# A change to a kernel

A Trainium2 kernel in raw Bass. Each change is traced through the code before it is run; then its result is given, and at the end why.

## The inputs

From the reference program:

~~~python
D_MODEL = 1024
BATCH = 1
SEQ = 512
DEPTH = 1
POOL_WINDOWS = (2, 4, 8, 16)
POOL_GROUPS = len(POOL_WINDOWS)
POOL_WIDTH = D_MODEL
POOL_GROUP = POOL_WIDTH // POOL_GROUPS
SGU_CHUNK = 128
SGU_WIDTH = D_MODEL
SGU_HEADS = 8
SGU_HEAD_DIM = SGU_WIDTH // SGU_HEADS
N_BRANCHES = 2
IN_WIDTH = POOL_WIDTH + 2 * SGU_WIDTH + N_BRANCHES * D_MODEL
D_FF = 2816
CONV_WIDTH = 3
PLE_DIM = 256
EPS = 1e-6
DEPTH_2 = 2
N_MIXERS = 2
A_HEADS = 16
A_KV_HEADS = 2
A_HEAD_DIM = 64
WINDOW = 128
BLOCK = 128
NUM_BUCKETS = 32
MAX_DISTANCE = 128
B_HEADS = 16
Q_LORA = 256
KV_LORA = 128
QK_NOPE = 64
QK_ROPE = 32
V_DIM = 64
ROPE_BASE = 10000.0
NEG = -1e30
N_A_LAYERS = (DEPTH_2 + 1) // 2
N_B_LAYERS = DEPTH_2 // 2
A_IN_COLS = (A_HEADS + 2 * A_KV_HEADS) * A_HEAD_DIM
B_IN_COLS = Q_LORA + KV_LORA + QK_ROPE
_drawn_inputs = setup_inputs
def setup_inputs(seed=0):
    out = dict(first_inputs(seed))
    for name, value in second_inputs(seed + 1).items():
        if name != "x":
            out[name + "_2"] = value
    return out
def setup_inputs(seed=0):
    import zlib
    import numpy as np
    out = dict(_drawn_inputs(seed))
    spreads = {}
    factors = {'sgu_norm': 8.0,
     'b_spatial': 3.188,
     'conv_b': 3.411,
     'ple_norm': 6.614,
     'a_q_gain_2': 6.822,
     'a_k_gain_2': 6.367,
     'a_sinks_2': 3.137,
     'b_q_norm_2': 8.0,
     'b_kv_norm_2': 5.158,
     'b_q_gain_2': 8.0,
     'b_k_gain_2': 7.998}
    for name, (base, spread) in spreads.items():
        noise = np.random.default_rng([zlib.crc32(name.encode()), seed]).standard_normal(out[name].shape)
        drawn = base * np.exp(spread * noise) if base else spread * noise
        out[name] = __import__('jax').numpy.asarray(drawn.astype(out[name].dtype))
    for name, factor in factors.items():
        out[name] = (out[name] * factor).astype(out[name].dtype)
    return out
~~~

## The kernel

This version passes the check below. Parts that the changes do not touch are left out, as marked.

~~~python
import math
from contextlib import ExitStack
import numpy as np
import concourse.bass as bass
from concourse import mybir
F32 = mybir.dt.float32
F32R = mybir.dt.float32r
BF16 = mybir.dt.bfloat16
I32 = mybir.dt.int32
ALU = mybir.AluOpType
ACT = mybir.ActivationFunctionType
AX = mybir.AxisListType
T, D, DFF = 512, 1024, 2816
# ... lines 14 to 26 left out
        self.events, self.vacant, self.latest, self.final = {}, {}, {}, False
    def at(self, name):
        if name in self.events:
            return self.events[name]
        assert not self.final, name
        return None, 0
# ... lines 33 to 40 left out
    def up(self, *names, free=None):
        self.n += self.step
        event = (self.sem, self.n)
        if not self.table.final:
            for name in names:
                assert name not in self.table.events, name
                self.table.events[name] = event
            for name in free if isinstance(free, list) else [free] if free else []:
                self.table.vacant.setdefault(name, []).append(event)
        self.table.latest[self.engine] = event
        return self.sem, self.step
# ... lines 52 to 54 left out
    def wait_ge(self, sem, value):
        if value and self.known.get(sem.name, 0) < value:
            self.known[sem.name] = value
            self.e.wait_ge(sem, value)
# ... lines 59 to 65 left out
        self.slots, self.home, self.before = list(slots), home, before
        self.holder, self.i = [None] * len(slots), -1
    def take(self, name):
        assert name not in self.home, name
        self.i = (self.i + 1) % len(self.slots)
        self.home[name], self.before[name] = self.slots[self.i], self.holder[self.i]
        self.holder[self.i] = name
        return name
# ... lines 74 to 88 left out
def weight_tiles(a):
    tiles = []
    def square(src, k, c0, w=256):
        return [(0, k, w, src[:, c0:c0 + w])]
    def rows4(src, i):
        return [(0, 2, 1024, src[256 * i:256 * i + 256, :])]
    def ffn(tag, wa, wb, off, wd):
        for h, (c0, n) in enumerate(THIRDS):
            for j in range(n // 2):
# ... lines 98 to 104 stand in the diff
    for i in range(2):
        tiles.append(("ga", i, square(win, 8, 3072 + 256 * i)))
    tiles.append(("wpool", 0, [(0, 8, 256, a["w_pool"][0].rearrange("g c d -> (g c) d"))]))
    for i in range(4):
        if i > 1:
            tiles.append(("ga", i, square(win, 8, 3072 + 256 * i)))
        tiles.append(("wa", i, square(a["w_branch_a"][0], 8, 256 * i)))
    for i in range(4):
        tiles.append(("v", i, square(win, 8, 2048 + 256 * i)))
    for i in range(4):
        tiles.append(("u", i, square(win, 8, 1024 + 256 * i)))
    for i in range(4):
        tiles.append(("gb", i, square(win, 8, 4096 + 256 * i)))
        tiles.append(("wb", i, square(a["w_branch_b"][0], 8, 256 * i)))
    for i in range(4):
        tiles.append(("wo", i, square(a["w_out"][0], 8, 256 * i)))
# ... lines 121 to 138 left out
        for half in range(2):
# ... lines 140 to 143 left out
def order(tiles):
    steps, home, before = [], {}, {}
    banks, tmps = Ring(range(8), home, before), Ring(range(3), home, before)
    NW = len(tiles)
    now = {"load": 0, "split": 0, "use": 0, "low": "dve", "R": None, "h": None, "norm": None}
    xv, pv, pfree = [0] * 8, [0] * 16, [None] * 16
    todo, extras = [], []
    def do(*step):
        steps.append(step)
# ... lines 153 to 172 left out
        for _ in range(n):
# ... lines 174 to 177 left out
    def pkeys():
        return [("p", q, pv[q]) for q in range(16)]
    def dense(names, n, K, src, vi=0, base=0, kw=0, scaled=False, wide=False, ring=None, frees=None):
# ... lines 181 to 206 left out
    def h_pair(c, gname, base=0):
# ... lines 208 to 227 left out
        todo[steps_at[0]], todo[steps_at[1]] = first, second
    def norm_begin_twice(nver, R):
# ... lines 230 to 239 left out
        def third():
            tmps.take(("t_diag1", nver))
            banks.take(("b_spread1", nver))
            for c in range(8):
                xv[c] += 1
            do("norm2_x", nver, list(xv))
        todo[:] = [lambda: None, first, second, lambda: None, lambda: None, third]
    def norm_begin_rows(nver):
        do("mark", ("norm", nver))
        now["norm"] = nver
        def first():
            banks.take(("b_cols", nver))
            do("norm_rows", nver)
        todo[:] = [first]
# ... lines 254 to 259 stand in the diff
                    extra(4)
                ba, bb = ([(tag + x, h, j, c) for c in range(2)] for x in "ab")
                apart = kind == "conv" and j == n // 2 - 1
                na = next_tile(tag + "a", (h, j), 1 if begins else 2)
                dense(ba, na, 8, "H", scaled=not begins, wide=begins)
                do("used", na)
                if begins:
# ... lines 267 to 269 left out
                    do("used", nb)
                    scale(ba)
                for c in range(2):
                    t = tmps.take(("t_a", tag, h, j, c))
                    if kind == "conv":
                        do("conv", ba[c], t, c0 + 2 * j + c)
# ... lines 276 to 280 left out
                if not begins:
                    nb = next_tile(tag + "b", (h, j), 1 if apart else 2)
                    if not apart:
                        dense(bb, nb, 8, "H", scaled=True)
                        do("used", nb)
                for c in range(2):
                    t = ("t_a", tag, h, j, c)
                    if apart:
                        dense([bb[c]], nb, 8, "H", kw=c, scaled=True)
                        if c:
                            do("used", nb)
                    if kind == "conv":
                        u = tmps.take(("t_b", tag, h, j, c))
                        do("conv", bb[c], u, 22 + c0 + 2 * j + c)
                        do("glu_conv", t, u)
                    else:
                        do("glu", t, bb[c])
                    pair_p(base + 2 * j + c, "tmp", t, ("glu", t))
            if h == 2:
                h_new(tag + "_after")
# ... lines 301 to 325 stand in the diff
            do("keep_warm", ("b_xin", c), 24 if c == 0 else 28)
        do("x_in", c)
    do("consts")
    do("gains_load")
    do("x_load", 0)
    load()
# ... lines 332 to 412 left out
    banks.i = -1
# ... lines 414 to 417 left out
        for half in range(2):
# ... lines 419 to 424 left out
    for half in range(2):
# ... lines 426 to 475 left out
        extras.append(lambda h=h: do("fill", h))
# ... lines 477 to 535 left out
        extras.append(lambda ch=ch: do("bias_compare", ch))
# ... lines 537 to 550 left out
    attend_a_order(steps, banks, tmps, next_tile, norm_step, hkeys, pv, xv, h_new, h_pair, stats, add_x, do, dense)
    now["low"] = "dve"
    p_free("a_done", range(16))
    extras.append(lambda: do("trig"))
    extras.append(lambda: do("tables"))
    norm_begin("s1", "RF")
    ffn("s1", "glu", "s2", "ffn_norm1_2", 8)
    norm_begin("s2", "RF")
    ffn("s2", "glu", "b", "mix_norm_2", 8)
    norm_begin_rows("b")
    now["low"] = "pool"
    attend_b_order(banks, tmps, next_tile, norm_step, hkeys, h_new, h_pair, stats, add_x, do)
    now["low"] = "dve"
# ... lines 564 to 570 stand in the diff
    held = {}
    def run(n):
        for j, c in units[:n]:
            base = bases[j % len(bases)]
            if c == 0:
                held[j] = next_tile(name, j, 1)
            b = ring.take((name, j, c))
            do("dense", b, held[j], 0, 2, src, keys(), base, c, None)
            norm_step()
            add_x(c, b, 1.0)
            for x in [c - 1] * (j == 3 and c > 0) + [c] * (j == 3 and c == 7):
                if after:
                    after(x)
                if x < late:
                    sums(x)
            if c == 7:
                do("used", held[j])
        del units[:n]
# ... lines 589 to 592 left out
    for half in range(2):
# ... lines 594 to 610 left out
            do("used", tile[g])
# ... lines 612 to 648 left out
    banks.i = banks.holder.index(("a_kt", 1))
# ... lines 650 to 720 left out
            do("used", tile[g // 2])
# ... lines 722 to 733 left out
        do("b_out", b, tile["out"], i, c)
# ... lines 735 to 739 left out
            do("used", tile["out"])
# ... lines 741 to 776 left out
        for part in range(3) if i < 16 else ():
# ... lines 778 to 822 left out
def build(nc, a, out, ctx):
# ... lines 824 to 827 left out
    at, maybe = table.at, table.maybe
    def signal(engine, name, step=1):
        return Signal(table, engine, ctx.enter_context(nc.semaphore(name)), step)
    tiles = weight_tiles(a)
    NW = len(tiles)
    steps, home, before = order(tiles)
    X = sb("X", [128, 8, T])
    Hh, Hl = sb("Hh", [128, 8, T], F32R), sb("Hl", [128, 8, T], F32R)
    Ph, Pl = sb("Ph", [128, 16, T], F32R), sb("Pl", [128, 16, T], F32R)
    M = sb("M", [128, 8, T])
    RAW = sb("RAW", [128, 2, 2048])
    Wh, Wl = sb("Wh", [128, 3, 2048], F32R), sb("Wl", [128, 3, 2048], F32R)
    NT = 4
    TMP = sb("TMP", [128, NT, 528])
    Z = sb("Z", [128, 2048])
    WS = sb("WS", [128, 2, T], F32R)
    ident, ones = sb("ident", [128, 128]), sb("ones", [128, 128])
# ... lines 845 to 870 left out
    bank_full = signal("pe", "s_bank_full")
    w_hi, pair_hi, act_out = signal("act", "s_w_hi"), signal("act", "s_pair_hi"), signal("act", "s_act_out")
    w_lo, pair_lo, dve_out = signal("dve", "s_w_lo"), signal("dve", "s_pair_lo"), signal("dve", "s_dve_out")
    x_new = signal("dve", "s_x_new")
    w_lo_pool, pool_out = signal("pool", "s_w_lo_pool"), signal("pool", "s_pool_out")
    landed = {n: signal("dma", "d_" + n, 16) for n in (
# ... lines 877 to 879 left out
    def bank(name):
        return BANK[home[name]][:, :]
# ... lines 882 to 917 left out
    GU = 32
# ... lines 919 to 928 left out
    SEG = [(0, 128), (128, 384), (384, 640), (640, 896)]
    TURNED = [((0, 0), (0, 1), (1, 1), (1, 2)), ((2, 2), (2, 3), (3, 3))]
    SPAN = [(0, 0, 0, 256, 0), (1, 0, 256, 256, 128), (2, 1, 0, 256, 256), (3, 1, 256, 128, 384)]
# ... lines 932 to 951 left out
    PT = [[[pflat(W, 1536 + 1280 * y + z0, 1536 + 1280 * y + z1) for W in (Ph, Pl)]
           for z0, z1 in ((0, 512), (512, 1024), (1024, 1280))] for y in range(2)]
    vB = [[pflat(W, 4096 + 768 * x, 4864 + 768 * x).rearrange("p (n w) -> p n w", n=4) for W in (Ph, Pl)]
          for x in range(4)]
    OB = [(Hh[:, c, :], Hl[:, c, :]) for c in range(4)] + [(Ph[:, q, :], Pl[:, q, :]) for q in (14, 15, 0, 1)]
    PARTS_B = [[(3, 0)], [(2, 0), (0, 384)], [(1, 0)]]
    TURNED_B = [[(0, 0), (0, 1), (0, 2), (0, 3)], [(1, 1), (1, 2), (1, 3), (3, 3)], [(2, 2), (2, 3)]]
    SPAN_B = [(0, 0, 512), (1, 0, 384), (2, 0, 256), (1, 384, 128)]
    EB = [{3: Z[:, 0:512], 2: Z[:, 512:896], 0: Z[:, 896:1024], 1: Z[:, 1024:1280]},
          {3: M[:, 6, :], 2: Z[:, 1280:1664], 0: Z[:, 1664:1792], 1: Z[:, 1792:2048]},
          {3: TMP[:, home["t_e", 3], 16:528], 2: TMP[:, home["t_e", 2], 16:400], 0: M[:, 7, 256:384], 1: M[:, 7, 0:256]}]
    sc_b = 96 ** -0.5
# ... lines 964 to 969 stand in the diff
    def size(n):
        return max(o + k * w for o, k, w, _ in tiles[n][2])
    def halves(n):
        z = size(n)
        return (0, z // 2), (z // 2, z)
    def act_pair(src):
        return (Ph, Pl) if src == "P" else (Hh, Hl)
    def pe_program(pe):
        mm, turn = pe.e.matmul, pe.e.transpose
        def mm3(o, lh, ll, rh, rl, start, stop):
            mm(o, ll, rh, start=start, stop=False)
            mm(o, lh, rl, start=False, stop=False)
            return mm(o, lh, rh, start=False, stop=stop)
        def vacant(name):
            for event in vacated(name):
                pe.wait_ge(*event)
            return bank(name)
        def four(o, src, part=128):
            for n in range(4):
                last = turn(o[0:part, 128 * n:128 * n + 128], src(n), ident[:, :])
            return last
        def project(o, W, c0, w, blocks, stride, K, src, keys):
            for q, b in enumerate(blocks):
                for k in range(K):
                    pe.wait_ge(*at(keys[k]))
                    last = mm3(o[:, stride * q:stride * q + w], src[0][:, k, 128 * b:128 * b + 128],
# ... lines 996 to 998 left out
        for kind, *s in steps:
# ... lines 1000 to 1005 left out
            elif kind == "gains":
                o = vacant(("b_gains",))
                pe.wait_ge(*at("ident"))
                pe.wait_ge(*at("par0"))
                turn(o[:, 0:8], stage[0:8, 0:128], ident[0:8, 0:8]).then_inc(*bank_full.up(("b_gains",)))
            elif kind == "params":
                o = vacant(("b_par",))
                pe.wait_ge(*at("ident"))
# ... lines 1014 to 1016 left out
                ins.then_inc(*bank_full.up(("b_par",)))
            elif kind == "keep_warm":
                name, n = s
                o = vacant(name)
                pe.wait_ge(*at("ident"))
# ... lines 1022 to 1030 left out
            elif kind == "dense":
                b, n, vi, K, src, keys, base, c, frees = s
                wh, wl = weights(n, vi)
# ... lines 1034 to 1044 left out
            elif kind == "dense_wide":
                names, n, vi, K, src, keys, base, c0 = s
                wh, wl = weights(n, vi)
# ... lines 1048 to 1059 left out
            elif kind == "dense_wpool":
                b, n, g, c, keys = s
                wh, wl = weights(n, 0)
# ... lines 1063 to 1076 left out
            elif kind == "norm2_cols":
# ... lines 1078 to 1085 left out
                ins.then_inc(*bank_full.up(("b_cols", nv)))
            elif kind == "norm_spread":
                nv, _ = s
# ... lines 1089 to 1092 left out
            elif kind == "norm2_x":
                nv, _ = s
# ... lines 1095 to 1098 left out
            elif kind == "v":
                n, i, half, keys = s
                o = vacant(("v", i, half))
                pe.wait_ge(*at(("w_lo", n)))
                project(o, weights(n, 0), 0, 256, (2 * half, 2 * half + 1), 256, 8, (Hh, Hl), keys).then_inc(
                    *bank_full.up(("v", i, half)))
            elif kind == "ws_turn":
                for half in range(2):
# ... lines 1107 to 1110 left out
                    ins.then_inc(*bank_full.up(("b_ws", half)))
            elif kind == "mix":
# ... lines 1113 to 1116 left out
                for q in range(4):
                    sl, hc = slice(128 * q, 128 * q + 128), slice(128 * h, 128 * h + 128)
                    ins = mm3(o[:, sl], vh[:, q, hc], vl[:, q, hc], WS[:, 0, sl], WS[:, 1, sl], True, True)
                ins.then_inc(*bank_full.up(("b_mix", h)))
            elif kind == "turn_p":
# ... lines 1122 to 1124 left out
                four(o, lambda n: pm[:, n, 128 * c:128 * c + 128]).then_inc(*bank_full.up(("b_p", c)))
            elif kind == "bias_sum":
                ch, v = s
                o = vacant(("b_bias", ch, v))
                pe.wait_ge(*at(("compared", ch)))
                pe.wait_ge(*at("steps_h"))
                for half in range(2):
                    q0 = 64 * half + 16 * v
                    for j in range(3):
                        ins = mm(o, steps_h[:, j, 64 - 64 * half:192 - 64 * half],
# ... lines 1135 to 1146 stand in the diff
                pe.wait_ge(*at(("w_lo", n)))
                project(o, weights(n, 0), 0, 256, (2 * half, 2 * half + 1), 256, 8, (Hh, Hl), keys).then_inc(
                    *bank_full.up(("akv", half)))
            elif kind == "a_q":
                g, b, n, keys = s
                o = vacant(("aq", g, b))
                pe.wait_ge(*at(("w_lo", n)))
                project(o, weights(n, 0), 0, 256, (b,), 256, 8, (Hh, Hl), keys).then_inc(*bank_full.up(("aq", g, b)))
            elif kind == "a_k_turn":
# ... lines 1156 to 1158 left out
                four(o, lambda n: kd[:, n, g, :, :].rearrange("p u d -> p (u d)")).then_inc(*bank_full.up(("a_kt", g)))
            elif kind == "a_q_turn":
# ... lines 1161 to 1163 left out
                four(o, lambda n: QB[(4 * g + n) % 5][:, 128 * hp:128 * hp + 128]).then_inc(*bank_full.up(("a_qt", g, hp)))
            elif kind == "a_scores":
# ... lines 1166 to 1170 left out
                for m in range(2):
# ... lines 1172 to 1177 left out
                    ins.then_inc(*bank_full.up(("a_s", h, m)))
            elif kind == "a_turns":
# ... lines 1180 to 1186 left out
                ins.then_inc(*bank_full.up(("a_t", h, m)))
            elif kind == "a_values":
                h, keys = s
                slot, kv, odd = 4 + 2 * (h % 2), h // 8, h % 2
                o = bank(("a_o", h // 2)) if odd else vacant(("a_o", h // 2))
                pe.wait_ge(*at(keys[0]))
                pe.wait_ge(*at(keys[1]))
# ... lines 1194 to 1196 left out
                for j in (0, 2, 1, 3):
                    _, m, z, w, q0 = SPAN[j]
                    ins = mm3(o[:, q0:q0 + w], vP[0][:, j, kv, half], vP[1][:, j, kv, half], Ph[:, slot + m, z:z + w],
                              Pl[:, slot + m, z:z + w], not odd and j == 0, bool(odd and j == 3))
                ins.then_inc(*bank_full.up(("a_v", h)))
            elif kind == "b_latent":
                i, n, keys = s
                wh, wl = weights(n, 0)
# ... lines 1205 to 1211 left out
            elif kind == "b_kr":
                n, keys = s
                wh, wl = weights(n, 0)
# ... lines 1215 to 1292 left out
            elif kind == "b_out":
                b, n, i, c = s
                wh, wl = weights(n, 0)
# ... lines 1296 to 1303 left out
    def act_program(act):
        run = act.e.activation
        def vacant(name):
            for event in vacated(name):
                act.wait_ge(*event)
            return tmp(name)
        def all_gone(name):
            for event in gone(name):
                act.wait_ge(*event)
        for kind, *s in steps:
            if kind == "mark":
                table.alias((s[0], "act"), "act")
            elif kind == "split":
                n, _ = s
# ... lines 1318 to 1332 left out
            elif kind == "h_pair":
                ver, c, xver, gname, base = s
# ... lines 1335 to 1374 left out
            elif kind == "pool_scale":
                b, q, ver = s
# ... lines 1377 to 1379 left out
            elif kind == "pair":
                q, ver, src, name, key, free = s
# ... lines 1382 to 1390 left out
            elif kind == "v":
                n, i, half, _ = s
# ... lines 1393 to 1401 left out
                run(vh[:, 2 * half:2 * half + 2, 256 * i:256 * i + 256], vv.rearrange("p (q d) -> p q d", q=2),
                    ACT.Copy).then_inc(*pair_hi.up(("v_hi", i, half)))
# ... lines 1404 to 1407 left out
                ins.then_inc(*act_out.up(("v_sq", i, half), free=[("t_vq", i, half), ("t_v", i, half)]))
            elif kind == "ws_pair":
# ... lines 1410 to 1413 left out
                run(WS[:, 0, :], tmp(("t_ws", h)), ACT.Copy).then_inc(*pair_hi.up(("ws_hi", h)))
            elif kind == "mix_pair":
                h, ver = s
                act.wait_ge(*at(("mixed", h)))
                act.wait_ge(*at(("wa_done", "pe")))
                run(Ph[:, 8 + h, :], tmp(("t_mix", h)), ACT.Copy).then_inc(*pair_hi.up(("p_hi", 8 + h, ver)))
            elif kind == "u_gelu":
                h, = s
                act.wait_ge(*at(("scaled", ("u", h))))
                run(vacant(("t_u", h)), bank(("u", h)), ACT.Gelu).then_inc(*act_out.up(("u_gelu", h), free=("u", h)))
            elif kind == "branch_b":
                c, t, b, ver = s
                act.wait_ge(*at(("branch", c)))
                act.wait_ge(*at(("sgu_done", "pe")))
                run(Ph[:, c, :], M[:, c, :], ACT.Copy).then_inc(*pair_hi.up(("p_hi", c, ver)))
            elif kind == "bias_sum":
# ... lines 1430 to 1432 left out
                if ch:
                    act.wait_ge(*at(("bias_stored", ch - 1, 3)))
                all_gone("gate_done")
                run(Z[:, 512 * v:512 * v + 512], bank(b), ACT.Copy).then_inc(*act_out.up(("bias_part", ch, v), free=b))
            elif kind == "silu":
                b, t = s
                act.wait_ge(*at(("scaled", b)))
                run(vacant(t), bank(b), ACT.Silu).then_inc(*act_out.up(("silu", t), free=b))
            elif kind == "conv":
                b, t, cc = s
                act.wait_ge(*at(("scaled", b)))
                run(vacant(t), bank(b), ACT.Identity, bias=convp(-1, cc), scale=convp(2, cc)).then_inc(
                    *act_out.up(("conv_in", t)))
            elif kind == "gelu":
                t, key = s
                act.wait_ge(*at(key))
                run(tmp(t), tmp(t), ACT.Gelu).then_inc(*act_out.up(("gelu", t)))
            elif kind == "ple":
                c, = s
                act.wait_ge(*at(("ple", c)))
                all_gone("f_done")
                act.wait_ge(*at("filled"))
                run(M[:, c, :], bank(("ple", c)), ACT.Copy).then_inc(*act_out.up(("ple_m", c), free=("ple", c)))
            elif kind == "gate_x":
# ... lines 1457 to 1468 stand in the diff
                act.wait_ge(*at("coangle"))
                run(rope[:, 5, :], rope[:, 3, :], ACT.Sin).then_inc(*act_out.up("cosine"))
            elif kind == "a_begin":
                all_gone(("norm", "a"))
            elif kind == "a_kv":
# ... lines 1474 to 1481 left out
                ins.then_inc(*act_out.up(("a_ksq", half)))
                for q in range(2):
                    n = 2 * half + q
                    ins = run(vP[0][:, n, :, 64:128], bv[:, q, 2:4, :], ACT.Copy, scale=rs4[:, n:n + 1])
# ... lines 1486 to 1488 left out
            elif kind == "a_q_out":
# ... lines 1490 to 1493 left out
                run(sq, o, ACT.Square, scale=rs4[:, b:b + 1]).then_inc(*act_out.up(("a_qsq", g, b)))
# ... lines 1495 to 1499 left out
                run(QB[u % 5], o, ACT.Copy, scale=rs4[:, b:b + 1]).then_inc(
                    *act_out.up(("a_q", g, b), free=("aq", g, b)))
            elif kind == "a_k_turn":
                g, = s
                act.wait_ge(*at(("a_kt", g)))
                run(Ph[:, g, :], bank(("a_kt", g)), ACT.Copy, scale=gk_a).then_inc(*pair_hi.up(("a_kT_hi", g)))
# ... lines 1506 to 1514 left out
            elif kind == "a_exp":
# ... lines 1516 to 1522 left out
                run(es, nm, ACT.Exp, bias=sinkc[:, h:h + 1]).then_inc(*act_out.up(("a_exp", h)))
            elif kind == "a_pt":
                h, m, q, _ = s
# ... lines 1526 to 1532 left out
            elif kind == "b_latent":
                i, _, _ = s
# ... lines 1535 to 1550 left out
            elif kind == "b_unit":
                g, u, _ = s
# ... lines 1553 to 1611 left out
    def dve_program(dve):
        tt, ts, stt, copy, reduce = (dve.e.tensor_tensor, dve.e.tensor_scalar, dve.e.scalar_tensor_tensor,
                                     dve.e.tensor_copy, dve.e.tensor_reduce)
        rsqrts = []
        def vacant(name):
            for event in vacated(name):
                dve.wait_ge(*event)
            return tmp(name)
        def all_gone(name):
            for event in gone(name):
                dve.wait_ge(*event)
        def rsqrt(dst, src, n, name, free=None):
# ... lines 1624 to 1652 left out
        for kind, *s in steps:
# ... lines 1654 to 1678 left out
            elif kind == "h_pair":
                ver, c, xver, gname, base = s
# ... lines 1681 to 1683 left out
            elif kind == "stats":
                nv, c, _ = s
# ... lines 1686 to 1701 left out
            elif kind == "norm2_cols":
# ... lines 1703 to 1706 left out
                v1, v2 = nt[:, 0:4], nt[:, 4:8]
# ... lines 1708 to 1730 left out
            elif kind == "pool":
                g, c, _, nv = s
# ... lines 1733 to 1752 left out
            elif kind == "pool_low":
                g, c, ver = s
                q, z0 = 2 * g + c, ("t_pool", g, c, 0)
                low_of("p", q, ver, tmp(z0), ("p_hi", q, ver), z0)
            elif kind == "pool_scale":
                b, q, ver = s
# ... lines 1759 to 1761 left out
            elif kind == "pair":
                q, ver, src, name, key, free = s
# ... lines 1764 to 1769 left out
            elif kind == "branch_b":
                c, t, b, ver = s
# ... lines 1772 to 1778 left out
            elif kind == "v":
                n, i, half, _ = s
# ... lines 1781 to 1816 left out
            elif kind == "mix_pair":
                h, ver = s
# ... lines 1819 to 1827 left out
            elif kind == "bias_table":
# ... lines 1829 to 1839 left out
                for j in range(3):
# ... lines 1841 to 1843 left out
                    copy(step_of, d).then_inc(*dve_out.up(("drb", j)))
# ... lines 1845 to 1850 left out
            elif kind == "bias_compare":
# ... lines 1852 to 1857 left out
                keys = bass.AP(pkf[:, :].tensor, pkf[:, :].offset + GU * ch, [list(pkf[:, :].ap[0]), [1, 128], [1, GU]])
# ... lines 1859 to 1867 left out
            elif kind == "conv":
# ... lines 1869 to 1871 left out
                stt(v[:, 1:T], o[:, 0:T - 1], convp(1, cc), v[:, 1:T], ALU.mult, ALU.add).then_inc(
                    *dve_out.up(("conv1", t)))
                dve.wait_ge(*at(("conv1", t)))
                stt(v[:, 2:T], o[:, 0:T - 2], convp(0, cc), v[:, 2:T], ALU.mult, ALU.add).then_inc(
# ... lines 1876 to 1881 left out
            elif kind == "add_x":
                c, b, factor, ver = s
                dve.wait_ge(*at(b))
                dve.wait_ge(*at(("x", ver - 1, c)))
                for name in ("x_sq", "x_sq2", "x_h"):
                    dve.wait_ge(*maybe((name, ver - 1, c)))
                stt(X[:, c, :], bank(b), factor, X[:, c, :], ALU.mult, ALU.add).then_inc(*x_new.up(("x", ver, c), free=b))
# ... lines 1889 to 1892 left out
            elif kind == "gate_x":
                cc, b, t, ver = s
                dve.wait_ge(*at(("sigmoid", t)))
                dve.wait_ge(*at(("ple_m", cc)))
                tt(tmp(t), tmp(t), M[:, cc, :], ALU.mult).then_inc(*dve_out.up(("gated_ple", cc)))
                dve.wait_ge(*at(("gated_ple", cc)))
                dve.wait_ge(*at(("x", ver - 1, cc)))
# ... lines 1900 to 1911 stand in the diff
                c2 = float(np.float32(TWO_PI - c1))
                c3 = float(np.float32(TWO_PI - c1 - c2))
                MAGIC = 12582912.0
                PI = float(np.nextafter(np.float32(math.pi), np.float32(0)))
                ang, kk, r, t_ = rope[:, 0, :], rope[:, 1, :], rope[:, 2, :], rope[:, 3, :]
                dve.wait_ge(*at("small"))
                all_gone(("norm", "s1"))
                copy(posf, smi[:, :]).then_inc(*dve_out.up("posf"))
# ... lines 1920 to 1926 left out
                ts(kk, kk, MAGIC, None, ALU.add).then_inc(*dve_out.up("turns_up"))
                dve.wait_ge(*at("turns_up"))
                ts(kk, kk, -MAGIC, None, ALU.add).then_inc(*dve_out.up("turns_whole"))
                dve.wait_ge(*at("turns_whole"))
                stt(r, kk, -c1, ang, ALU.mult, ALU.add).then_inc(*dve_out.up("rest1"))
                dve.wait_ge(*at("rest1"))
                stt(r, kk, -c2, r, ALU.mult, ALU.add).then_inc(*dve_out.up("rest2"))
                dve.wait_ge(*at("rest2"))
                stt(r, kk, -c3, r, ALU.mult, ALU.add).then_inc(*dve_out.up("rest3"))
# ... lines 1936 to 1942 left out
                ts(t_, t_, -1.0, math.pi / 2, ALU.mult, ALU.add).then_inc(*dve_out.up("coangle"))
# ... lines 1944 to 2021 left out
            elif kind == "a_soft":
# ... lines 2023 to 2026 left out
                for m in range(2):
# ... lines 2028 to 2032 left out
                    for n in (2 * m, 2 * m + 1):
                        z0, z1 = SEG[n]
                        c0 = SEG[2 * m][0]
# ... lines 2036 to 2046 left out
            elif kind == "a_pt":
                h, m, q, ver = s
# ... lines 2049 to 2054 left out
            elif kind == "b_latent":
                i, _, _ = s
# ... lines 2057 to 2104 left out
            elif kind == "b_unit":
                g, u, _ = s
# ... lines 2107 to 2164 left out
    def pool_program(pool):
        memset, select, tt = pool.e.memset, pool.e.affine_select, pool.e.tensor_tensor
        for kind, *s in steps:
# ... lines 2168 to 2198 left out
            elif kind == "stats":
                nv, c, _ = s
# ... lines 2201 to 2205 left out
            elif kind == "stats2":
                c, _ = s
# ... lines 2208 to 2259 left out
            elif kind == "b_rotate":
# ... lines 2261 to 2276 left out
                tt(q[:, :, :, 80:96], t0[:, :, :, 16:32], t2, ALU.add).then_inc(*pool_out.up(("b_rot", g)))
            elif kind == "b_norm":
                g, c0, c1 = s
# ... lines 2280 to 2290 left out
                tt(v, ss[g % 2][:, c0:c1], v_scale[:, c0:c1], ALU.mult).then_inc(*pool_out.up(("b_y", g, c0, "scaled")))
                pool.wait_ge(*at(("b_y", g, c0, "scaled")))
                tt(v, v, v_shift[:, c0:c1], ALU.add).then_inc(*pool_out.up(("b_y", g, c0, "mean")))
                pool.wait_ge(*at(("b_y", g, c0, "mean")))
                tt(y, v, mhalf.broadcast_to([128, c1 - c0]), ALU.pow).then_inc(*pool_out.up(("b_y", g, c0)))
                pool.wait_ge(*at(("b_y", g, c0)))
                tt(fac[g % 2][:, c0:c1], y, y_scale[:, c0:c1], ALU.mult).then_inc(
# ... lines 2298 to 2311 left out
                tt(kf[:, :, 0:64], kf[:, :, 0:64], fk.unsqueeze(2).broadcast_to([128, 8, 64]), ALU.mult).then_inc(
                    *pool_out.up(("b_ks", g)))
            elif kind == "b_sum":
                h, = s
                y, E = 4 * (h % 4), EB[h % 3]
                pool.wait_ge(*at(("b_rsum", h)))
# ... lines 2318 to 2325 stand in the diff
        for kind, *s in steps:
            if kind == "load":
                n, = s
                parts = tiles[n][2]
                if n > 1:
                    sp.wait_ge(*at(("w_lo", n - 2)))
                for i, (o, k, w, src) in enumerate(parts):
                    dma(RAW[:, n % 2, o:o + k * w].rearrange("p (k w) -> p k w", k=k),
                        src.rearrange("(k p) w -> p k w", p=128)).then_inc(
                        *landed[f"raw{n % 2}"].up(*([("raw", n)] if i == len(parts) - 1 else [])))
            elif kind == "x_load":
                half, = s
                sl = slice(512 * half, 512 * half + 512)
                dma(xm[:, :, sl], a["x"][0, 0:384, sl].rearrange("(n p) d -> p n d", p=128)).then_inc(
                    *landed[f"x{half}"].up())
                dma(Z[:, sl], a["x"][0, 384:512, sl]).then_inc(*landed[f"x{half}"].up(("x_landed", half)))
            elif kind == "params_load":
                for name, n in PARS[1:]:
                    dma(stage[col[name]:col[name] + n, 0:128], flat(a[name]).rearrange("(c p) -> c p", p=128)).then_inc(
                        *landed["par"].up())
                cw = a["conv_w"][0].rearrange("k (c p) -> (k c) p", p=128)
                dma(stage[0:44, 128:256], flat(a["conv_b"]).rearrange("(c p) -> c p", p=128)).then_inc(*landed["par"].up())
                dma(stage[44:88, 128:256], cw[0:44, :]).then_inc(*landed["par"].up())
                dma(stage[0:88, 256:384], cw[44:132, :]).then_inc(*landed["par"].up("par"))
            elif kind == "small_loads":
                sp.wait_ge(*at(("b_xin", 7)))
                dma(wsp, a["w_spatial"][0].rearrange("h t s -> t h s")).then_inc(*landed["ws"].up())
                dma(Z[:, 1024:2048], flat(a["b_spatial"]).rearrange("(o n) -> o n", o=1).broadcast_to(
                    [128, 1024])).then_inc(*landed["ws"].up("ws_landed"))
                sp.wait_ge(*at("const"))
                dma(smi[:, :], pos.rearrange("(n p) -> p n", p=128)).then_inc(*landed["sm"].up())
                dma(sinkc, a["a_sinks_2"].broadcast_to([128, 16])).then_inc(*landed["sm"].up())
                for name, d in (("a_q_gain_2", gq_a), ("a_k_gain_2", gk_a)):
                    gcol = flat(a[name]).rearrange("(n o) -> n o", o=1)
                    dma(d[0:64, :], gcol).then_inc(*landed["sm"].up())
                    dma(d[64:128, :], gcol).then_inc(*landed["sm"].up())
                for i, (name, d, row) in enumerate((("b_q_gain_2", gq_b, grow_q), ("b_k_gain_2", gk_b, grow_k))):
                    dma(d[0:64, :], flat(a[name]).rearrange("(n o) -> n o", o=1)[0:64, :]).then_inc(*landed["sm"].up())
                    dma(row, a[name][:, 64:96].broadcast_to([128, 32])).then_inc(
                        *landed["sm"].up(*(["small"] if i else [])))
                dma(PS[0:128], pos[0:128]).then_inc(*landed["pos"].up())
                dma(PS[128:640], pos).then_inc(*landed["pos"].up("pos"))
            elif kind == "fill":
                h, = s
                sp.wait_ge(*at("neg_rows"))
                dma(BS[8 * h:8 * h + 8].rearrange("a q s -> (a q) s").rearrange("(n p) s -> p n s", p=128),
                    M[:, 0:2, :].rearrange("p a b -> p (a b)").rearrange("p (n s) -> p n s", n=4)).then_inc(
                    *landed["fill"].up(*(["filled"] if h == 15 else [])))
            elif kind == "bias_consts":
                rb = a["rel_bias_2"]
                sp.wait_ge(*at("rb_zero"))
                for n in range(4):
                    dma(rb2[32 * n:32 * n + 32, 0:16], rb).then_inc(*landed["rb"].up())
                    dma(rb2[32 * n + 1:32 * n + 32, 16:32], rb[0:31, :]).then_inc(
                        *landed["rb"].up(*(["rb"] if n == 3 else [])))
                sp.wait_ge(*at("pos"))
                for n in range(4):
                    dma(pki[32 * n:32 * n + 32, 0:255], PS[1 + 128 * n:256 + 128 * n].rearrange(
                        "(o n) -> o n", o=1).broadcast_to([32, 255])).then_inc(*landed["pos2"].up())
# ... lines 2385 to 2387 left out
            elif kind == "load_p":
                for event in gone("wo_done"):
                    sp.wait_ge(*event)
                dma(pm, a["p"][0, 0].rearrange("(n p) d -> p n d", p=128)).then_inc(*landed["p"].up("p_landed"))
            elif kind == "bias_write":
                ch, v = s
                sp.wait_ge(*at(("bias_part", ch, v)))
                sp.wait_ge(*at("filled"))
                dst = bass.AP(BS.tensor, 1 + GU * ch + 16 * v * 257, [[64 * 256, 128], [257, 16], [1, GU]])
                dma(dst, acc[:, 16 * v:16 * v + 16, :]).then_inc(*landed["bw"].up(("bias_stored", ch, v)))
            elif kind == "a_bias":
                h, = s
                b = BR[h % 2]
                sp.wait_ge(*at(("bias_stored", 3, 3)))
                for event in gone(("norm", "a")):
                    sp.wait_ge(*event)
                if h > 1:
                    sp.wait_ge(*at(("a_biased", h - 2, 1)))
                for half in range(2):
                    part, row = slice(64 * half, 64 * half + 64), (64 * half + h) * 64 * 256 - 64 * half
                    src = bass.AP(BS.tensor, row + 16 * 64 * 256, [[256, 64], [16 * 64 * 256, 3], [1, 256]])
# ... lines 2409 to 2421 stand in the diff
    programs = (pe_program, act_program, dve_program, pool_program, sp_program)
    for one in programs:
        one(Engine(Still()))
    table.final = True
    for s in (bank_full, w_hi, pair_hi, act_out, w_lo, pair_lo, dve_out, x_new, w_lo_pool, pool_out, *landed.values()):
# ... lines 2427 to 2451 left out
~~~

## The check

Each version is built for the chip and then run in the instruction-level simulator with its race detector on. The run must end, and the outputs must be finite and agree with the reference within bounds. A version can fail by a data race, a semaphore race, a deadlock, NaN or inf, wrong values, a read of memory that it has not written, or a refusal by the build. The simulator fills memory that was never written with NaN and refuses most reads of bytes that still belong to an earlier tile.

## Change 1, to the kernel above

~~~diff
--- before.py
+++ after.py
@@ -98,7 +98,12 @@
                 tiles.append((tag + "a", (h, j), square(wa, 8, 128 * c0 + 256 * j)))
                 tiles.append((tag + "b", (h, j), square(wb, 8, off + 128 * c0 + 256 * j)))
             for i in range(4):
-                tiles.append((tag + "d", (h, i), [(0, n, 256, wd[128 * c0:128 * (c0 + n), 256 * i:256 * i + 256])]))
+                if (tag, h) == ("s3", 2):
+                    half, k0 = i // 2, c0 + n // 2 * (i % 2)
+                    tiles.append((tag + "d", (h, i), [(0, n // 2, 512, wd[128 * k0:128 * (k0 + n // 2),
+                                                                          512 * half:512 * half + 512])]))
+                else:
+                    tiles.append((tag + "d", (h, i), [(0, n, 256, wd[128 * c0:128 * (c0 + n), 256 * i:256 * i + 256])]))
     win = a["w_in"][0]
     for i in range(4):
         tiles.append(("pool", i, square(win, 8, 256 * i)))
@@ -254,6 +259,9 @@
     def ffn(tag, kind, nver=None, after=None, after_base=0, mid=None):
         for h, (c0, n) in enumerate(THIRDS):
             base = 8 * (h % 2)
+            last = (tag, h) == ("s3", 2)
+            if last:
+                todo[:] = [lambda i=i: x_turn(i // 4, i % 4) for i in range(8)]
             for j in range(n // 2):
                 begins = (h, j) == (0, 0)
                 if not begins:
@@ -301,25 +309,34 @@
                 do("mark", ("mfree", tag))
             for i in range(4):
                 extra(4)
-                if tag == "s3" and h == 2 and i:
-                    out_tile(i - 1)
                 if mid and (h, i) == (2, 2):
                     mid()
                 nd = next_tile(tag + "d", (h, i))
+                if last:
+                    out_rows(i, nd, n // 2, base)
+                    continue
                 bd = [(tag + "d", h, i, c) for c in range(2)]
                 dense(bd, nd, n, "P", base=base, wide=i == 0)
                 do("used", nd)
                 for c in range(2):
                     add_x(2 * i + c, bd[c], 1.0 if kind == "conv" else 0.5)
-                    if h == 2 and tag != "s3":
+                    if h == 2:
                         if after:
                             h_pair(2 * i + c, after, after_base)
                         stats(2 * i + c, nver)
             p_free(("p_free", tag, h), range(base, base + 8))
-    def out_tile(i):
-        for c in range(2):
-            banks.take(("b_out", i, c))
-        do("out_tile", i, xv[2 * i], xv[2 * i + 1])
+    def x_turn(half, b):
+        banks.take(("b_xt", half, b))
+        do("x_turn", half, b, xv[4 * half:4 * half + 4])
+    def out_rows(i, n, K, base):
+        half, part = i // 2, i % 2
+        for b in range(4):
+            if part == 0:
+                banks.take(("b_out", half, b))
+            do("out_product", half, b, n, K, part, pkeys(), base + K * part)
+            if part:
+                do("out_add", half, b)
+        do("used", n)
     def x_in(c):
         banks.take(("b_xin", c))
         if c in (0, 4):
@@ -564,7 +581,6 @@
     p_free("b_done", range(16))
     norm_begin("s3", "RF", (0, 2))
     ffn("s3", "glu")
-    out_tile(3)
     return steps, home, before
 def out_partial(name, src, bases, keys, ring, next_tile, norm_step, add_x, do, after=None, sums=None, late=8):
     units = [(j, c) for j in range(4) for c in range(8)]
@@ -964,6 +980,9 @@
     TAB = ropt[:, :, :].rearrange("p (e s a) b -> p e s (a b)", e=2, s=2)
     def table_of(e, s):
         return TAB[:, e, s, :].rearrange("p (n d) -> p n d", n=4)
+    def x_rows(half, b):
+        i = 4 * half + b
+        return Z[:, 0:512] if i == 7 else M[:, 7 if i == 6 else i, :]
     def weights(n, vi):
         o, k, w, _ = tiles[n][2][vi]
         return tuple(W[:, n % 3, o:o + k * w].rearrange("p (k w) -> p k w", k=k) for W in (Wh, Wl))
@@ -1135,12 +1154,23 @@
                                  Gv[:, q0:q0 + 16, :].rearrange("p q u -> p (q u)"), start=(half, j) == (0, 0),
                                  stop=(half, j) == (1, 2))
                 ins.then_inc(*bank_full.up(("b_bias", ch, v)))
-            elif kind == "out_tile":
-                i, v0, v1 = s
-                for c, ver in enumerate((v0, v1)):
-                    o = vacant(("b_out", i, c))
-                    pe.wait_ge(*at(("x", ver, 2 * i + c)))
-                    four(o, lambda n: X[:, 2 * i + c, 128 * n:128 * n + 128]).then_inc(*bank_full.up(("b_out", i, c)))
+            elif kind == "x_turn":
+                half, b, vers = s
+                o = vacant(("b_xt", half, b))
+                for j, ver in enumerate(vers):
+                    pe.wait_ge(*at(("x", ver, 4 * half + j)))
+                    ins = turn(o[:, 128 * j:128 * j + 128], X[:, 4 * half + j, 128 * b:128 * b + 128], ident[:, :])
+                ins.then_inc(*bank_full.up(("b_xt", half, b)))
+            elif kind == "out_product":
+                half, b, n, K, part, keys, base = s
+                wh, wl = weights(n, 0)
+                pe.wait_ge(*at(("w_lo", n)))
+                o = bank(("b_out", half, b)) if part else vacant(("b_out", half, b))
+                for k in range(K):
+                    pe.wait_ge(*at(keys[base + k]))
+                    ins = mm3(o, Ph[:, base + k, 128 * b:128 * b + 128], Pl[:, base + k, 128 * b:128 * b + 128],
+                              wh[:, k, :], wl[:, k, :], part == 0 and k == 0, part == 1 and k == K - 1)
+                ins.then_inc(*bank_full.up(("b_out", half, b) if part else ("out_begun", half, b)))
             elif kind == "a_kv_product":
                 half, n, keys = s
                 o = vacant(("akv", half))
@@ -1457,12 +1487,12 @@
                 cc, b, t, _ = s
                 act.wait_ge(*at(("scaled", b)))
                 run(vacant(t), bank(b), ACT.Sigmoid).then_inc(*act_out.up(("sigmoid", t), free=b))
-            elif kind == "out_tile":
-                i, _, _ = s
-                act.wait_ge(*at(("b_out", i, 1)))
-                all_gone(("mfree", "s3"))
-                run(out_m(i)[:, :, 128:256], bank(("b_out", i, 1)).rearrange("p (n d) -> p n d", n=4), ACT.Copy).then_inc(
-                    *act_out.up(("out_m", i, 1), free=("b_out", i, 1)))
+            elif kind == "x_turn":
+                half, b, _ = s
+                act.wait_ge(*at(("b_xt", half, b)))
+                all_gone("b_done")
+                run(x_rows(half, b), bank(("b_xt", half, b)), ACT.Copy).then_inc(
+                    *act_out.up(("x_rows", half, b), free=("b_xt", half, b)))
             elif kind == "trig":
                 act.wait_ge(*at("angle"))
                 run(rope[:, 4, :], rope[:, 2, :], ACT.Sin).then_inc(*act_out.up("sine"))
@@ -1900,12 +1930,12 @@
                 for name in ("x_sq", "x_h"):
                     dve.wait_ge(*maybe((name, ver - 1, cc)))
                 tt(X[:, cc, :], X[:, cc, :], tmp(t), ALU.add).then_inc(*x_new.up(("x", ver, cc), free=t))
-            elif kind == "out_tile":
-                i, _, _ = s
-                dve.wait_ge(*at(("b_out", i, 0)))
-                all_gone(("mfree", "s3"))
-                copy(out_m(i)[:, :, 0:128], bank(("b_out", i, 0)).rearrange("p (n d) -> p n d", n=4)).then_inc(
-                    *dve_out.up(("out_m", i, 0), free=("b_out", i, 0)))
+            elif kind == "out_add":
+                half, b = s
+                dve.wait_ge(*at(("b_out", half, b)))
+                dve.wait_ge(*at(("x_rows", half, b)))
+                stt(x_rows(half, b), bank(("b_out", half, b)), 0.5, x_rows(half, b), ALU.mult, ALU.add).then_inc(
+                    *dve_out.up(("out_rows", half, b), free=("b_out", half, b)))
             elif kind == "trig":
                 TWO_PI = 2 * math.pi
                 c1 = float(np.float32(6.28125))
@@ -2318,8 +2348,6 @@
                 for n in range(4):
                     ins = tt(E[n], E[n], sums[:, y + n:y + n + 1].broadcast_to([128, 128 * (n + 1)]), ALU.mult)
                 ins.then_inc(*pool_out.up(("b_scaled", h)))
-    def out_m(i):
-        return M[:, 2 * i:2 * i + 2, :].rearrange("p a b -> p (a b)").rearrange("p (n d) -> p n d", n=4)
     def sp_program(sp):
         dma = sp.e.dma_start
         pos = flat(a["positions_2"])
@@ -2409,13 +2437,12 @@
                     dma(b[part, 128:896].rearrange("p (n s) -> p n s", n=3), src).then_inc(*landed[f"bias{h % 2}"].up())
                     dma(b[part, 0:128], bass.AP(BS.tensor, row + 128, [[256, 64], [1, 128]])).then_inc(
                         *landed[f"bias{h % 2}"].up(*([("bias", h)] if half else [])))
-            elif kind == "out_tile":
-                i, _, _ = s
-                sp.wait_ge(*at(("out_m", i, 0)))
-                sp.wait_ge(*at(("out_m", i, 1)))
-                dma(out[0, :, 256 * i:256 * i + 256].rearrange("(n p) d -> p n d", p=128), out_m(i)).then_inc(
-                    *landed["out"].up(("out", i)))
-        for name in (("out", 3), ("bias_stored", 3, 3), "filled", "pos"):
+            elif kind == "out_add":
+                half, b = s
+                sp.wait_ge(*at(("out_rows", half, b)))
+                dma(out[0, 128 * b:128 * b + 128, 512 * half:512 * half + 512], x_rows(half, b)).then_inc(
+                    *landed["out"].up(("out", half, b)))
+        for name in (("out", 1, 3), ("bias_stored", 3, 3), "filled", "pos"):
             sp.wait_ge(*at(name))
     norms = ["mix", "f", "ple", "s0", "a", "s1", "s2", "b", "s3"]
     sq_before = dict(zip(norms, [None] + norms))
~~~

### Trace

1. The hunks in order.
- `weight_tiles`: for `("s3", 2)` the four down tiles become `n // 2` row chunks by 512 columns.
- `ffn`: eight `x_turn` closures go into `todo`. The last third calls `out_rows` and skips `dense`/`add_x`.
- Helpers: `out_tile` gives way to `x_turn` (banks `b_xt`) and `out_rows` (banks `b_out`). The trailing `out_tile(3)` goes.
- `x_rows`: M rows 0 to 5, M row 7, and Z[0:512].
- PE: `x_turn` and `out_product`. ACT: `x_turn`. DVE: `out_add`. SP: eight stores and a final wait on `("out", 1, 3)`.
- Removed: `out_m` and the two `("mfree", "s3")` waits.

2. Weight tiles. A normal down tile of n chunks takes 256n columns and RAW holds 2048, so n is at most 8. DFF is 22 chunks and n is even, which gives 8, 8 and 6 in some order. `THIRDS` itself is left out. Take c0 = 16, n = 6. Tile i=0 has half 0, k0 = 16, rows 2048 to 2431, columns 0 to 511. Tile i=1 has k0 = 19, rows 2432 to 2815. Tiles i=2 and 3 repeat these rows for columns 512 to 1023. Coverage is exact. The size is 3*512 = 1536 (2048 if n were 8). `halves` gives 0, 768, 1536, and the load rearrangement has k = 3, p = 128. The tile count and names are unchanged, so `next_tile` meets the same sequence.

3. Is the product right? In `out_product`, `weights(n, 0)` is [128, 3, 512]. The stationary operand is `Ph[:, base + k, 128b:128b+128]`, 128 by 128. The output is 128 tokens by 512 features, 2 KiB, exactly one bank. Here `base` is 8*(2%2) = 0. Part 0 passes 0 and uses P slots 0, 1, 2 with chunks 16, 17, 18. Part 1 passes 3 and uses slots 3, 4, 5 with chunks 19, 20, 21. `keys[base + k]` indexes the sixteen `pkeys()` by the same slot. Rows and weights pair correctly.

4. Accumulation across two tiles. `start` is true only at part 0, k 0, on the first of the three matmuls; `stop` only at part 1, last k. Four banks are taken at i=0 and kept through i=1, which uses `bank(...)`. Four more are taken at i=2. The Trainium skill's PSUM page says that `first_mm` clears the written bits of the whole bank in the quadrants written. The four open groups lie in four different banks, and the four groups of half 1 take the other four of the ring of eight. No open sum is cleared.

5. Residual. `x_turn` puts `X[:, 4*half + j, 128b:...]` transposed at columns 128j of its bank, so rows are tokens and columns are features 512*half + 128j onward. Which X is that? Thirds 0 and 1 still go through `add_x` with factor 0.5. The closures read `xv` when run, during third 2, after those adds are in the list. PE waits on `("x", ver, 4*half + j)` for each of the four. Third 2 no longer changes X, and `out_add` adds 0.5 times the bank. The sum matches the old one.

6. Are all eight turns issued before `out_rows`? `todo` is drained by `norm_step`, whose body and its calls in `dense` are left out. The last third has at least 3 pairs, 2 matrices each, 2 names each: 12 units. One pop per unit drains eight. One pop per `dense` call would give only six. The printed `norm_begin("s3", "RF", (0, 2))` places its second step at index 2, while `begins` makes only two `dense` calls before `scale(ba)`. That placement fits a pop per bank name, as `out_partial` also does per unit. So the evidence favours twelve pops.

7. The destination memory. ACT waits `all_gone("b_done")` before writing. Attention B uses M[6], M[7] and Z through `EB`; the mark comes after `attend_b_order`, so its PE, ACT, DVE and Pool users are covered. The removed wait was on `("mfree", "s3")`, marked after the gate products. What in M could still be live then? The scale row `RF` is the candidate, since `scaled=True` persists into third 2. Its declaration is left out. The mapping skips M[6] (`7 if i == 6 else i`) and sends row 7 to Z, which is coherent with one live row at M[6]. Squares for the s3 norm, wherever they are, were consumed before third 0's scaled banks, and those precede the X version that PE waits for. No printed line reads the chosen rows later.

8. Bank ring with the turns interleaved. A pair takes four product banks plus up to four `b_xt` banks, so a reuse comes at the earliest about one pair later. `b_xt` is freed by ACT in its own step, gate banks by Silu, value banks by `glu`. Every wait points at an earlier step or at an earlier engine's part of the same step. All programs walk the same list, so no cycle forms. `("b_out", half, b)` is freed by DVE and nothing takes that bank afterwards.

9. Names and engines. `("out_begun", half, b)` and `("b_out", half, b)` are each raised once, as are `("x_rows", ...)` and `("out_rows", ...)`. ACT copies fp32 from PSUM to SBUF. DVE's `stt` has one PSUM tensor and one SBUF tensor, within the one-PSUM-input limit that the Trainium skill's PSUM page sets. DVE waits for both the product and the row copy. The two engines therefore never write a row unordered, and the bank has only DVE as reader after PE's event.

10. Stores. SP waits `("out_rows", half, b)` and writes a disjoint 128 by 512 block. Eight stores raise one semaphore to 128, and the only wait, on `("out", 1, 3)`, is for that full total. The Trainium skill's DMA page warns that an intermediate value does not prove an earlier DMA landed; no intermediate value is used here. The eight blocks cover 512 by 1024.

11. Tile release. `do("used", n)` follows the four products, and `continue` skips only the old body; `p_free` still runs after the loop. The old `h_pair`/`stats` exclusion for s3 is now vacuous, because its last third never reaches that line.

12. Weighing. No certain fault was found. The riskiest accesses are the early writes to M and Z without `mfree`, closed by `all_gone("b_done")` and the skipped M row, and the draining of eight turns, closed by at least twelve product units. Both lean partly on lines left out. The forecast is a pass.

Verdict before the run: it passes the check (chance of passing: 81 in 100).

### Result

The version passed the check. It also gave the right result on a Trainium2 chip.

## Why change 1 passed

A near version failed with a data race:

~~~text
RaceCondition: Single-core race (core 0)
WRITE(Wh) without proper synchronization with prior op READ(Wh) which is PE instruction #12606, but this WRITE is only synchronized with PE instructions through #12576.
Prior Instruction I-13891 :  PE Matmult out=[dt.float32@bank7_set:[[512, 128], [1, 512]]] in=[dt.float32r@Wh_set+2048:[[6144, 128], [1, 512]], dt.float32r@Ph_set+384:[[8192, 128], [1, 128]]] start_tensor_calc=False stop_tensor_calc=False tile_size=(128, 128) tile_position=(0, 0) 
[cut]
~~~

From that version to this one:

~~~diff
--- before.py
+++ after.py
@@ -1171,6 +1171,5 @@
                     ins = mm3(o, Ph[:, base + k, 128 * b:128 * b + 128], Pl[:, base + k, 128 * b:128 * b + 128],
                               wh[:, k, :], wl[:, k, :], part == 0 and k == 0, part == 1 and k == K - 1)
-                if part:
-                    ins.then_inc(*bank_full.up(("b_out", half, b)))
+                ins.then_inc(*bank_full.up(("b_out", half, b) if part else ("out_begun", half, b)))
             elif kind == "a_kv_product":
                 half, n, keys = s
~~~

The place that could most easily have broken is the release of a weight slot after a part-0 tile. `weights(n, 0)` reads `W[:, n % 3, ...]`, so a later split overwrites that slot, and `do("used", n)` marks it free after the four products of a part. The event behind such a mark is a semaphore value that PE has raised; `up` records it with `self.table.latest[self.engine] = event`. How `used` turns into a wait is on left-out lines, so the use of `latest` is likely, not printed.

In this version every `out_product` increments: `ins.then_inc(*bank_full.up(("b_out", half, b) if part else ("out_begun", half, b)))`. The mark after part 0 therefore covers its last matmul.

In the near version only `if part:` increments. After part 0 PE's latest event is an older one, and the split into the slot waits for too little. The message shows this: a WRITE to `Wh` against PE's READ #12606, "only synchronized with PE instructions through #12576". The READ has `start_tensor_calc=False stop_tensor_calc=False` and takes `Ph_set+384`, a product that closes no group, as all of part 0's are. Nobody needs `("out_begun", ...)` by name in the printed lines; its worth is the increment. The rule comes from the code and the message.

The trace in hindsight. The forecast was right, but the deciding point was passed over. Step 11 says "`do("used", n)` follows the four products" without asking which PE increment backs it, and step 9 counts `("out_begun", half, b)` only as a unique name. Step 12 names the M and Z writes as riskiest. Step 7's clause "those precede the X version that PE waits for" holds: third 0's scaled banks come before third 1's down tiles, whose `add_x` makes the latest X version, the one that PE waits for. Steps 2, 6, 7 and 8 rest on left-out lines (`THIRDS`, `norm_step`, the place of `RF`); step 6 guesses the pops. The result settles, for the simulator and this chip run, that the turns are issued and the M rows are free.

To carry over. When one accumulation group is split over several weight tiles, check that the last matmul reading each tile, or a later matmul or drain on PE, raises a semaphore before that tile's slot is marked used, even where no reader waits for the partial sum.
